# A change to a kernel

A Trainium2 kernel in raw Bass. Each change is traced through the code before it is run; then its result is given, and at the end why.

## The inputs

From the reference program:

~~~python
D_MODEL = 1024
BATCH = 1
SEQ = 256
DEPTH = 1
DEC_BATCH = 1
DEC_SEQ = 64
PAST_LEN = 512
CHUNK = 64
EPS = 1e-6
D_S5 = 512
S5_GROUP = 16
S5_GROUPS = D_S5 // S5_GROUP
S5_STATE = 64
ML_HEADS = 4
ML_HEAD_DIM = 128
D_ML = ML_HEADS * ML_HEAD_DIM
N_EXPERTS = 32
TOP_K = 4
D_FF = 1024
SWIGLU_LIMIT = 7.0
SWIGLU_ALPHA = 1.702
MOE_BLOCK = 128
D_IN = D_S5 + 4 * D_ML + 2 * ML_HEADS + 2 * D_MODEL
kernel_name = 'hybrid_s5_mlstm_moe_stream_step'
~~~

The reference program's inputs, by name, type and shape:

~~~text
x_prompt: float32 [1, 256, 1024]
x_sample: float32 [1, 64, 1024]
state_s5_re: float32 [1, 1, 32, 64]
state_s5_im: float32 [1, 1, 32, 64]
state_ml_C: float32 [1, 1, 4, 128, 128]
state_ml_n: float32 [1, 1, 4, 128]
state_ml_m: float32 [1, 1, 4]
norm_mix: float32 [1, 1024]
w_in: float32 [1, 1024, 4616]
b_ig: float32 [1, 4]
b_fg: float32 [1, 4]
s5_a_re: float32 [1, 32, 64]
s5_a_im: float32 [1, 32, 64]
s5_log_dt: float32 [1, 32]
s5_b_re: float32 [1, 32, 64, 16]
s5_b_im: float32 [1, 32, 64, 16]
s5_c_re: float32 [1, 32, 16, 64]
s5_c_im: float32 [1, 32, 16, 64]
s5_d: float32 [1, 512]
w_s5_glu: float32 [1, 512, 2048]
ml_gn: float32 [1, 512]
w_ml_out: float32 [1, 512, 1024]
w_out: float32 [1, 1024, 1024]
norm_moe: float32 [1, 1024]
w_router: float32 [1, 1024, 32]
b_router: float32 [1, 32]
w_gate_up: float32 [1, 32, 1024, 2048]
b_gate_up: float32 [1, 32, 2048]
w_down: float32 [1, 32, 1024, 1024]
b_down: float32 [1, 32, 1024]
norm_final: float32 [1024]
~~~

## The kernel

This version passes the check below. Parts that the changes do not touch are left out, as marked.

~~~python
from contextlib import ExitStack
import numpy as np
import concourse.bass as bass
from concourse import mybir
P = 128
ALU = mybir.AluOpType
ACT = mybir.ActivationFunctionType
AX_X = mybir.AxisListType.X
F32 = mybir.dt.float32
BF16 = mybir.dt.bfloat16
I32 = mybir.dt.int32
U32 = mybir.dt.uint32
D = 1024
DK = D // P
TP, TS = 256, 64
T = TP + TS
TILES = [(0, 128), (128, 128), (256, 64)]
CH = 64
NC = T // CH
NCP = TP // CH
DS5, S5G, S5C, S5P = 512, 32, 16, 64
NJ = S5G * S5P // P
H, HD = 4, 128
NE, TOPK, FF = 32, 4, 1024
FK = FF // P
SLOT = 64
MAXB = -(-T // SLOT)
EPS = 1e-6
LIMIT, ALPHA = 7.0, 1.702
D_IN = DS5 + 4 * H * HD + 2 * H + 2 * D
GATE0 = DS5 + 4 * H * HD
TWO_PI = 6.283185307179586
# ... lines 33 to 35 left out
PI_IN = 3.1415925
ROUND = 1.5 * 2 ** 23
C_ID, C_TRI, C_ONE, C_SLOT, C_EXP = 0, 128, 256, 384, 512
C_KEEP = 544
C_CAUSAL, C_PAR, C_HEAD, C_SEG = 544, 608, 610, 1122
C_ALL = C_SEG + T
CHUNK = 2048
RING = 16
GU_CHUNKS, DN_CHUNKS = DK, FK // 2
CHUNKS = GU_CHUNKS + DN_CHUNKS
TURN = 4
# ... lines 47 to 63 left out
def hybrid_stream_step(nc, a, out):
    with ExitStack() as ctx:
        def sb(name, shape, dt=F32):
            return ctx.enter_context(nc.sbuf_tensor(name, shape, dt))
        sems = {}
        def S(name):
            if name not in sems:
                sems[name] = ctx.enter_context(nc.semaphore(name))
            return sems[name]
        class Order:
            def __init__(self, eng, name):
                self.eng, self.sem, self.count = eng, S(name), 0
            def start(self, ins):
                self.count += 1
                ins.then_inc(self.sem, 1)
            def wait(self):
                self.eng.wait_ge(self.sem, self.count)
            def __call__(self, ins):
                self.start(ins)
                self.wait()
        FIRST = CHUNKS * CHUNK
        big = sb("big", [P, FIRST + 3 * DK * T + 4 * T])
        ring, after = big[:, 0:FIRST], big[:, FIRST:]
        m2 = sb("m2", [P, 12288])
        acc = sb("acc", [P, 3, D])
        uT = sb("uT", [P, 4, T])
        bg = sb("bg", [P, NE, 2, FK])
        cst = sb("cst", [P, C_KEEP])
# ... lines 92 to 98 left out
        psum = ctx.enter_context(nc.psum_tensor("psum", [P, 8, 512], F32))
        PJ = [psum[:, 0], psum[:, 1], psum[:, 4], psum[:, 5]]
        GU, DN, XB, PTB, CB = 0, 2, 4, 5, 6
        XT = (2, 6, 4)
        ident = cst[:, C_ID:C_ID + P]
        ones = cst[:, C_ONE:C_ONE + P]
        def flat(t):
            n = len(t.shape)
            if n == 2:
                return t[:, :]
            names = " ".join("abcde"[:n - 1])
            return t.rearrange(f"p {names} -> p ({names})")
        def cut(ap, *dims):
            names = "abcde"[:len(dims)]
            return ap.rearrange(f"p ({' '.join(names)}) -> p {' '.join(names)}", **dict(zip(names, dims)))
# ... lines 114 to 117 left out
            def __init__(self, buf, start=0, end=None):
                self.buf, self.at, self.end = buf, start, end or buf.shape[1]
            def take(self, *dims):
                n = int(np.prod(dims))
                self.at += n
                assert self.at <= self.end
                return cut(self.buf[:, self.at - n:self.at], *dims) if len(dims) > 1 else self.buf[:, self.at - n:self.at]
# ... lines 125 to 129 left out
        WORK = r.at
# ... lines 131 to 134 left out
        WORK_END = r.at
# ... lines 136 to 143 left out
        hn = w.take(H, HD)[0:CH]
        vw = w.take(H, HD + 1)[0:CH]
        w = Space(ring)
        stage = [(w.take(H, HD), w.take(HD)[0:H]) for _ in range(2)]
        stage5 = w.take(4, P)[0:NJ]
        w = Space(flat(gates[:, :, :, :]))
        prm = w.take(20, P)[0:NJ]
        (A_RE, A_IM, H0R, H0I, DAI, RED, MAG, COS, SIN, FR, FI, X0, X1, X2, DEN, LDT) = range(16)
        btmp = w.take(4, P)
        vecs = w.take(P)[0:16]
        c0n = w.take(H, P)
        n0n = w.take(P)[0:H]
        gS, gM = gates[:, 0], gates[:, 1]
        wr = cut(m2[:, 0:3 * CHUNK], 3, CHUNK)
        w = Space(m2, 3 * CHUNK)
        xn = w.take(3, D)
        w = Space(m2, 3 * CHUNK)
        ttmp = [w.take(NJ // 2, P), w.take(NJ // 2, P)]
        btmp2 = w.take(4, NJ, S5C)
        w = Space(m2, 3 * CHUNK)
        kn = w.take(NC, H, HD)[0:CH]
        WT_AT = w.at
        wt = w.take(H, NC, CH)[0:CH]
        cn = w.take(2, H, HD + 1)
        cn0 = w.take(H, HD + 1)
        gtmp = [m2[:, m2.shape[1] - T:], m2[:, WT_AT:WT_AT + T]]
        vn = cut(flat(acc[:, :, :])[0:CH, 0:NC * H * (HD + 1)], NC, H, HD + 1)
        w = Space(m2, 0, 3 * CHUNK)
        gus = w.take(2 * 512)
        hb = w.take(FK, 2, SLOT)
        osb = w.take(2 * 512)
        xeT, sg, hT = w.take(DK, SLOT), w.take(FK, SLOT), w.take(FK, SLOT)
        pb = cut(w.take(96).bitcast(BF16), 3, SLOT)
        pw = w.take(3, P)
        pt = w.take(T)
        cur = w.take(6)
        w = Space(m2, 3 * CHUNK)
        parts = cut(w.take(3 * 3 * D // 2).bitcast(BF16), 3, 3, D)
        nmb = w.take(D)
        rest = cut(m2[:, CHUNK:CHUNK + 3 * D], 3, D)
        square2 = cut(m2[:, 0:3 * D], 3, D)
        bd3 = cut(w.take(D // 2).bitcast(BF16), 1, D)[0:3 * NE, 0]
        nfb = nmb
        sel = cut(flat(uT[:, :, :])[:, 0:NE * SLOT // 2].bitcast(BF16), NE, SLOT)[0:3 * NE]
        bdn = flat(oT[:, :, :])[0:3 * NE, 0:D]
        w = Space(flat(gates[:, :, :, :]), DK * T)
        xm01 = w.take(2, D)
        xm = [xm01[:, 0], xm01[:, 1], flat(gates[:, :, :, :])[:, 0:D]]
        brt = flat(oT[:, :, :])[:, D:D + NE]
        wrt = cut(flat(uT[:, :, :])[:, D:4 * T], DK, NE)
        w = Space(sm)
        pcol = w.take(7, NJ)
        M_FR, M_FI, M_MAG, M_COS, M_SIN, M_H0R, M_H0I = range(7)
        fin = w.take(4, NJ)
        wcol = w.take(3, NC, H)[0:CH]
        dec = w.take(H, NC)
        bns, mv = w.take(H, 6), w.take(H, 2)
        den = w.take(2 * H)
        bcol = w.take(2)
        top = [(w.take(NE), w.take(8), w.take(8).bitcast(U32), w.take(16)) for _ in TILES]
        msk = w.take(3, NE)
        tk = w.take(NE)
        (R_IG, R_LF, R_B, R_M, R_A, R_AL, R_WI, R_WE) = range(8)
        rows = [oT[0:H, k, :] for k in range(4)]
        rows += [flat(cn)[0:H, k * T:(k + 1) * T] for k in range(3)]
        rows.insert(R_M, rm[:, :])
        def by_chunk(k):
            return cut(rows[k], NC, CH)
        x_rows = [a["x_prompt"][0, 0:128, :], a["x_prompt"][0, 128:256, :], a["x_sample"][0, :, :]]
        y_rows = [out[0][0, 0:128, :], out[0][0, 128:256, :], out[1][0, :, :]]
        w_in = a["w_in"][0].rearrange("(k p) n -> p k n", p=P)
        w_glu = a["w_s5_glu"][0].rearrange("(k p) n -> p k n", p=P)
        w_ml = a["w_ml_out"][0].rearrange("(k p) n -> p k n", p=P)
        w_out = a["w_out"][0].rearrange("(k p) n -> p k n", p=P)
        groups = []
        for g in range(18):
            c = 256 * g if g < 10 else GATE0 + 2 * H + 256 * (g - 10)
            groups.append([(DK, 0, w_in[:, :, c:c + 256])])
        for g in range(4):
            groups.append([(4, 0, w_glu[:, :, 256 * g:256 * g + 256]),
                           (4, 256, w_glu[:, :, D + 256 * g:D + 256 * g + 256])])
        for g in range(2):
            groups.append([(4, 0, w_ml[:, :, 512 * g:512 * g + 512])])
        for g in range(4):
            groups.append([(DK, 0, w_out[:, :, 256 * g:256 * g + 256])])
        landed, total = [], [0, 0, 0]
        for g, dmas in enumerate(groups):
            total[g % 3] += 16 * len(dmas)
            landed.append(total[g % 3])
        G_IN, G_GLU, G_ML, G_OUT = 0, 18, 22, 24
        T_GLU, T_ML, T_OUT = 36, 52, 60
        T_FOUR = 36
        def bank(j):
            return PJ[j % 2] if j < T_FOUR else PJ[j % 4]
        SETUP_BIAS, SETUP_STATE, SETUP_C, SETUP_B = 1, 2, 3, 4
        S5_AT, ML_AT = 9, 27
        plan = {j: [] for j in range(T_ML)}
        for j, step in ((2, "s5_columns"), (3, "gate_rows"), (3, "tables"), (4, "biases"), (4, "state_in"), (5, "c_matrix"),
                        (6, "b_matrix"), (7, "row_factors"), (8, "row_columns")):
            plan[j].append((step, 0))
        for h in range(H):
            plan[9 + h].append(("decay_matrix", h))
        for j in range(NJ + 2):
            if j < NJ:
                plan[S5_AT + j].append(("s5_in", j))
            if j >= 2:
                plan[S5_AT + j].append(("s5_out", j - 2))
        for c in range(NC):
            plan[17 + c].append(("natural", c))
        for h in range(H):
            plan[22 + h].append(("scores", h))
        for c in range(NC):
            plan[ML_AT + 2 * c].append(("chunk", c))
            plan[ML_AT + 2 * c].append(("group_root", c))
            plan[ML_AT + 2 * c + (2 if c < NCP else 3)].append(("turn", c))
        plan[38] += [("states_out", 0)]
        plan[40] += [("states_out", 1), ("s5_out_states", 0)]
        for j in plan:
            plan[j].sort(key=lambda s: s[0] == "chunk")
        def by_tile(x):
            return x.rearrange("(j g) s -> j (g s)", g=2)
        block = ctx.enter_context(nc.Block())
        def slot(r, c):
            return (r * CHUNKS + c) % RING
        def loads(turn_, r, c):
            return turn_ * (TURN * CHUNKS // RING) + (r * CHUNKS + c) // RING + 1
        def expert_chunk(eng, turn_, r, c):
            e, k = turn_ * TURN + r, slot(r, c)
            dst = big[:, k * CHUNK:(k + 1) * CHUNK]
            if c < GU_CHUNKS:
                src = a["w_gate_up"][0, bass.ds(e, 1), c * P:(c + 1) * P, :].rearrange("a p n -> p (a n)")
            else:
                row = 2 * (c - GU_CHUNKS) * P
                src = a["w_down"][0, bass.ds(e, 1), row:row + 2 * P, :].rearrange("a (k p) n -> p (a k) n", p=P)
                dst = cut(dst, 2, D)
            eng.dma_start(dst, src).then_inc(S(f"w_landed{k}"), 16)
        @block.sync
        def _(sp):
            for i, (t0, n) in enumerate(TILES):
                sp.dma_start(acc[0:n, i, :], x_rows[i]).then_inc(S(f"x_landed{i}"), 16)
            sp.dma_start(cst[:, :], a["consts"][:, 0:C_KEEP]).then_inc(S("cst_landed"), 16)
            sp.dma_start(vecs[0:8, :], a["norm_mix"][0].rearrange("(k p) -> k p", p=P)).then_inc(S("vecs_landed"), 16)
            sp.dma_start(vecs[8:12, :], a["s5_d"][0].rearrange("(k p) -> k p", p=P)).then_inc(S("vecs_landed"), 16)
            sp.dma_start(vecs[12:16, :], a["ml_gn"][0].rearrange("(k p) -> k p", p=P)).then_inc(S("vecs_landed"), 16)
            for g, dmas in enumerate(groups):
                if g >= 3:
                    sp.wait_ge(S("group_used"), g - 2)
                for kk, c0, src in dmas:
                    dst = cut(wr[:, g % 3], kk, CHUNK // kk)[:, :, c0:c0 + src.shape[2]]
                    sp.dma_start(dst, src).then_inc(S(f"slot_landed{g % 3}"), 16)
                if g == 0:
                    for n, x in ((A_RE, a["s5_a_re"][0]), (A_IM, a["s5_a_im"][0]), (H0R, a["state_s5_re"][0, 0]), (H0I, a["state_s5_im"][0, 0])):
                        sp.dma_start(prm[:, n, :], by_tile(x)).then_inc(S("prm_landed"), 16)
                    sp.dma_start(prm[:, LDT, 0:2], a["s5_log_dt"][0].rearrange("(j g) -> j g", g=2)).then_inc(S("prm_landed"), 16)
                if g == 23:
                    sp.wait_ge(S("hT_read"), NC)
                    sp.wait_ge(S("cn_ready"), NC)
                    sp.wait_ge(S("co_read"), 4)
                    for i, (t0, n) in enumerate(TILES):
                        sp.dma_start(acc[0:n, i, :], x_rows[i]).then_inc(S("res_landed"), 16)
                    sp.dma_start(nmb, a["norm_moe"][0:1, :].to_broadcast([P, D])).then_inc(S("res_landed"), 16)
                if g == 25:
                    sp.wait_ge(S("pj_done"), T_OUT)
                    sp.dma_start(brt, a["b_router"][0:1, :].to_broadcast([P, NE])).then_inc(S("wrt_landed"), 16)
                    for q in range(3):
                        sp.dma_start(bdn[q * NE:(q + 1) * NE, :], a["b_down"][0]).then_inc(S("bdn_landed"), 16)
                if g == 23:
                    sp.wait_ge(S("pj_done"), T_ML)
                    sp.dma_start(wrt, a["w_router"][0].rearrange("(k p) e -> p k e", p=P)).then_inc(S("wrt_landed"), 16)
                if g >= 24:
                    sp.wait_ge(S("states_stored"), 160)
                    for c in range((g - 24) * 3, (g - 23) * 3):
                        expert_chunk(sp, 0, 0, c)
            sp.wait_ge(S("xm_ready"), 3)
            sp.dma_start(nfb, a["norm_final"].rearrange("(a d) -> a d", a=1).to_broadcast([P, D])).then_inc(S("nfb_landed"), 16)
            sp.wait_ge(S("parts_ready"), 1)
            sp.wait_ge(S("rest"), 3)
            sp.wait_ge(S("logits"), 3)
            for c in range(RING - CHUNKS):
                expert_chunk(sp, 0, 1, c)
            sp.wait_ge(S("cum_ready"), 1)
            def load_expert(turn_, r, peeled=False):
                e = turn_ * TURN + r
                if r != 1 or not peeled:
                    before = sp.value_load(cum[0:1, bass.ds(e - 1, 1)], min_val=0, max_val=NE * MAXB)
                    for c in range(RING - CHUNKS):
                        sp.wait_ge(S("chunks_used"), before * CHUNKS + (c + 2 * CHUNKS - RING + 1))
                        expert_chunk(sp, turn_, r, c)
                before = sp.value_load(cum[0:1, bass.ds(e, 1)], min_val=1, max_val=NE * MAXB)
                for c in range(RING - CHUNKS, CHUNKS):
                    sp.wait_ge(S("chunks_used"), before * CHUNKS + (c + CHUNKS - RING + 1))
                    expert_chunk(sp, turn_, r, c)
            for r in range(1, TURN):
                load_expert(0, r, peeled=True)
            with sp.Fori(1, NE // TURN) as turn_:
                for r in range(TURN):
                    load_expert(turn_, r)
            for i, (t0, n) in enumerate(TILES):
                sp.wait_ge(S("y_ready"), i + 1)
                sp.dma_start(y_rows[i], acc[0:n, i, :]).then_inc(S("y_stored"), 16)
            sp.wait_ge(S("y_stored"), 48)
        @block.tensor
        def _(pe):
            def turn(dst, src, n):
                return pe.transpose(dst, src, ident[0:n, 0:n])
            def head(h, n):
                c = C_HEAD - C_KEEP + h * P
                return cst2[0:H, c:c + n]
            def last_read(j):
                return j // 2 if j < T_FOUR + 2 else j // 2 - 1
            def project(j, g, kk, rhs, col):
                pe.wait_ge(S(f"slot_landed{g % 3}"), landed[g])
                if j >= 2:
                    pe.wait_ge(S(f"pj_free{j % 2}"), last_read(j))
                w = cut(wr[:, g % 3], kk, CHUNK // kk)
                for k in range(kk):
                    mm = pe.matmul(bank(j)[:, 0:T], w[:, k, col:col + P], rhs[:, k, :], start=(k == 0), stop=(k == kk - 1))
                mm.then_inc(S("pj_done"), 1)
            def group_used(j):
                pe.wait_ge(S("pj_done"), j + 1)
                pe.sem_inc(S("group_used"), 1)
            def s5_columns(_):
                pe.wait_ge(S("prm_ready"), 1)
                for n, k in enumerate((FR, FI, MAG, COS, SIN, H0R, H0I)):
                    mm = turn(psum[:, 2, n * NJ:(n + 1) * NJ], prm[:, k, :], NJ)
                mm.then_inc(S("prmT"), 1)
            def gate_rows(_):
                pe.wait_ge(S("wg_landed"), 32)
                for k in range(DK):
                    mm = pe.matmul(psum[0:36, 5, 0:T], wg[:, k, :], xnT[:, k, :], start=(k == 0), stop=(k == DK - 1))
                mm.then_inc(S("gate_mm"), 1)
            def biases(_):
                pe.wait_ge(S("btmp_landed"), 16)
                for q in range(4):
                    mm = turn(psum[:, 3, q * P:(q + 1) * P], btmp[:, q, :], P)
                mm.then_inc(S("setup_turned"), 1)
            def state_in(_):
                pe.wait_ge(S("c0_landed"), 32)
                for h in range(H):
                    turn(psum[:, 6, h * P:(h + 1) * P], c0n[:, h, :], P)
                turn(psum[:, 7, 0:H], n0n, H).then_inc(S("setup_turned"), 1)
            def c_matrix(_):
                pe.wait_ge(S("cpad_ready"), 1)
                pe.wait_ge(S("setup_read"), SETUP_STATE)
                for k in range(2):
                    for q in range(4):
                        mm = turn(psum[:, 6 + k, q * P:(q + 1) * P], flat(cpad[:, k, q]), P)
                mm.then_inc(S("setup_turned"), 1)
            def b_matrix(_):
                pe.wait_ge(S("bpad_ready"), 1)
                pe.wait_ge(S("setup_read"), SETUP_C)
                for k in range(2):
                    for q in range(4):
                        mm = turn(psum[:, 6 + k, q * P:(q + 1) * P], flat(bpad[:, k, 4 * q:4 * q + 4]), P)
                mm.then_inc(S("setup_turned"), 1)
            def row_columns(_):
                pe.wait_ge(S("rows_ready"), 1)
                pe.wait_ge(S("pcol_ready"), 1)
                pe.wait_ge(S("setup_read"), SETUP_BIAS)
                for n, k in enumerate((R_WI, R_WE, R_M)):
                    for c in range(NC):
                        o = (n * NC + c) * H
                        turn(psum[0:CH, 2, o:o + H], by_chunk(k)[:, c, :], H)
                for h in range(H):
                    mm = pe.matmul(psum[:, 3, h * NC:(h + 1) * NC], head(h, P), by_chunk(R_WI)[:, :, CH - 1], start=True, stop=True)
                mm.then_inc(S("cols_mm"), 1)
            def decay_matrix(h):
                if h == 0:
                    pe.wait_ge(S("setup_read"), SETUP_B)
                if h >= 2:
                    pe.wait_ge(S("dm_read"), h - 1)
                b = 6 + h % 2
                pe.matmul(psum[0:CH, b, 0:T], head(h, CH), rows[R_AL], start=True, stop=False, skip_group_check=True)
                for c in range(NC):
                    mm = pe.matmul(psum[0:CH, b, c * CH:(c + 1) * CH], by_chunk(R_A)[:, c, :], head(h, CH),
                                   start=False, stop=(c == NC - 1), skip_group_check=True)
                mm.then_inc(S("dm_done"), 1)
            def s5_in(j):
                if j == 0:
                    pe.wait_ge(S("cols_ready"), 1)
                    pe.wait_ge(S("u_ready"), 1)
                else:
                    pe.wait_ge(S("bu_read"), j)
                for k in range(2):
                    mm = pe.matmul(psum[:, 2 + k, 0:T], btz[:, k, j, :], uT[:, j // 4, :], start=True, stop=True)
                mm.then_inc(S("bu_done"), 1)
            def s5_out(j):
                q, t = j % 4, j // 4
                pe.wait_ge(S("h_ready"), j + 1)
                if q == 0 and t > 0:
                    pe.wait_ge(S("y_read"), t)
                for k in range(2):
                    mm = pe.matmul(psum[32 * q:32 * q + 32, 4, 0:T], ctt[:, k, t, 32 * q:32 * q + 32], hh[:, j % 2, k, :],
                                   start=(k == 0), stop=(k == 1))
                mm.then_inc(S("y_done"), 1)
            def natural(c):
                for n, src in enumerate((kT, vT)):
                    i = 2 * c + n
                    if i == 0:
                        pe.wait_ge(S("qkv_ready"), 1)
                        pe.wait_ge(S("dm_read"), 4)
                    if i >= 2:
                        pe.wait_ge(S("nat_read"), i - 1)
                    for h in range(H):
                        mm = turn(psum[0:CH, 6 + i % 2, h * P:(h + 1) * P], src[:, h, c * CH:(c + 1) * CH], P)
                    mm.then_inc(S("nat_done"), 1)
            def scores(h):
                if h == 0:
                    pe.wait_ge(S("nat_read"), 2 * NC)
                if h >= 2:
                    pe.wait_ge(S("st_ready"), h - 1)
                for c in range(NC):
                    mm = pe.matmul(psum[0:CH, 6 + h % 2, c * CH:(c + 1) * CH], kT[:, h, c * CH:(c + 1) * CH],
                                   qT[:, h, c * CH:(c + 1) * CH], start=True, stop=True)
                mm.then_inc(S("sc_done"), 1)
            def two(b, h, n):
                return psum[0:n, b + h // 2, (h % 2) * (HD + 1):(h % 2 + 1) * (HD + 1)]
# ... lines 461 to 486 left out
            def turn_chunk(c):
                pe.wait_ge(S("hn_ready"), c + 1)
                for h in range(H):
                    mm = turn(psum[:, 2, h * CH:(h + 1) * CH], hn[:, h, :], CH)
                mm.then_inc(S("hT_done"), 1)
            def states_out(s):
                pe.wait_ge(S("cn_ready"), NC)
                if s == 1:
                    pe.wait_ge(S("co_read"), 2)
                for h in range(H):
                    turn(psum[:, 6, h * P:(h + 1) * P], cn[:, s, h, 0:HD], P)
                turn(psum[0:H, 7, 0:P], cn[:, s, :, HD], P).then_inc(S("co_done"), 1)
            def s5_out_states(_):
                pe.wait_ge(S("fin_ready"), 2 * NJ)
                pe.wait_ge(S("hT_read"), NC)
                for n in range(4):
                    mm = turn(psum[0:NJ, 2, n * P:(n + 1) * P], fin[:, n, :], P)
                mm.then_inc(S("finT"), 1)
            steps = dict(s5_columns=s5_columns, gate_rows=gate_rows, biases=biases, state_in=state_in,
                         c_matrix=c_matrix, b_matrix=b_matrix, row_columns=row_columns, decay_matrix=decay_matrix,
                         s5_in=s5_in, s5_out=s5_out, natural=natural, scores=scores, chunk=chunk, turn=turn_chunk,
                         states_out=states_out, s5_out_states=s5_out_states)
            pe.wait_ge(S("cst_landed"), 16)
            pe.wait_ge(S("vecs_landed"), 48)
# ... lines 511 to 518 left out
            for j in range(T_GLU):
# ... lines 520 to 522 left out
                if j == 2:
                    pe.wait_ge(S("cst2_landed"), 16)
                for step, i in plan[j]:
                    if step in steps:
                        steps[step](i)
            pe.wait_ge(S("gelu_ready"), 4)
            for i in range(16):
                j = T_GLU + i
                if j == T_FOUR + 2:
                    pe.wait_ge(S("num_read"), NC)
                project(j, G_GLU + i // 4, 4, uT, (i % 4 // 2) * P + (i % 2) * 256)
                if i % 4 == 3:
                    group_used(j)
                for step, n in plan[j]:
                    if step in steps:
                        steps[step](n)
# ... lines 539 to 546 left out
            for g in range(G_OUT, G_OUT + 4):
                pe.wait_ge(S(f"slot_landed{g % 3}"), landed[g])
                for i, (t0, n) in enumerate(TILES):
                    pe.wait_ge(S(f"pj_free{j % 2}"), last_read(j))
                    for k in range(DK):
                        mm = pe.matmul(bank(j)[0:n, 0:256], gS[:, k, t0:t0 + n], cut(wr[:, g % 3], DK, 256)[:, k, :],
                                       start=(k == 0), stop=(k == DK - 1))
                    mm.then_inc(S("pj_done"), 1)
                    j += 1
                group_used(j - 1)
            def rows_turned(i):
                t0, n = TILES[i]
                pe.wait_ge(S("xm_ready"), i + 1)
                for k in range(DK):
                    mm = turn(psum[:, XT[i] + k // 4, (k % 4) * P:(k % 4) * P + n], xm[i][0:n, k * P:(k + 1) * P], n)
                mm.then_inc(S("xmT"), 1)
            def logits(i):
                t0, n = TILES[i]
                pe.wait_ge(S("xmT_ready"), i + 1)
                for k in range(DK):
                    mm = pe.matmul(psum[0:n, i, 0:NE], xnT[:, k, t0:t0 + n], wrt[:, k, :],
                                   start=(k == 0), stop=(k == DK - 1))
                mm.then_inc(S("logits"), 1)
# ... lines 570 to 586 left out
            def gather(g):
                pe.wait_ge(S("p_ready"), g + 1)
                for k in range(DK):
                    for i in range(3):
                        for q in range(3):
                            mm = pe.matmul(psum[:, XB, k * SLOT:(k + 1) * SLOT], parts[:, q, i, k * P:(k + 1) * P], pb[:, i, :],
                                           start=(i == 0 and q == 0), stop=(i == 2 and q == 2))
                mm.then_inc(S("gathered"), 1)
            def combine(g, k):
                i, hf = k // 2, k % 2
                t0, n = TILES[i]
                if k == 0:
                    pe.wait_ge(S("osb_ready"), 2 * g + 2)
                    pe.wait_ge(S("pt_ready"), g + 1)
                pe.wait_ge(S("added"), 6 * g + k + 1)
                pe.matmul(psum[0:n, CB + hf, :], pt[:, t0:t0 + n], osb[:, hf * 512:(hf + 1) * 512],
                          start=True, stop=True).then_inc(S("combined"), 1)
            pe.wait_ge(S("sel_ready"), 3)
            pe.wait_ge(S("parts_ready"), 4)
            gather(0)
            pe.wait_ge(S("cum_ready"), 1)
            def expert(turn_, r):
                e = turn_ * TURN + r
                first = pe.value_load(cum[0:1, bass.ds(e, 1)], min_val=0, max_val=NE * MAXB)
                end = pe.value_load(cum[0:1, bass.ds(e + 1, 1)], min_val=1, max_val=NE * MAXB)
                with pe.Fori(first, end) as g:
                    pe.wait_ge(S("xe_ready"), g + 1)
                    pe.wait_ge(S("gus_ready"), 2 * g + 2)
                    for c in range(GU_CHUNKS):
                        pe.wait_ge(S(f"w_landed{slot(r, c)}"), 16 * loads(turn_, r, c))
                        for hf in range(2):
                            for gu in range(2):
                                base = slot(r, c) * CHUNK + gu * FF + hf * 512
                                mm = pe.matmul(psum[64 * gu:64 * gu + 64, GU + hf, :], xeT[:, c, :], big[:, base:base + 512],
                                               start=(c == 0), stop=(c == GU_CHUNKS - 1))
                        mm.then_inc(S("chunks_used"), 1)
                        if 1 <= c <= 4:
                            combine(g, c - 1)
                    combine(g, 4)
                    combine(g, 5)
                    pe.wait_ge(S("pw_ready"), g + 1)
                    for i, (t0, n) in enumerate(TILES):
                        mm = turn(psum[:, PTB, t0:t0 + n], pw[0:n, i, :], n)
                    mm.then_inc(S("pt_done"), 1)
                    pe.wait_ge(S("gus_ready"), 2 * g + 4)
                    pe.wait_ge(S("osb_ready"), 2 * g + 2)
                    for m in range(FK):
                        mm = turn(psum[:, DN + m // 4, (m % 4) * P:(m % 4 + 1) * P], gus[:, m * P:(m + 1) * P], P)
                        if m % 4 == 3:
                            mm.then_inc(S("turned"), 1)
                    gather(g + 1)
                    pe.wait_ge(S("biased"), 2 * g + 2)
                    for hf in range(2):
                        pe.matmul(psum[0:SLOT, DN + hf, :], sel[:, bass.ds(e, 1), :].rearrange("p o s -> p (o s)"),
                                  bd3[:, hf * 512:(hf + 1) * 512], start=True, stop=False, skip_group_check=True)
                    pe.wait_ge(S("hT_ready"), 2 * g + 2)
                    for c in range(DN_CHUNKS):
                        k_down = slot(r, GU_CHUNKS + c)
                        pe.wait_ge(S(f"w_landed{k_down}"), 16 * loads(turn_, r, GU_CHUNKS + c))
                        for hf in range(2):
                            for k in range(2):
                                base = k_down * CHUNK + k * D + hf * 512
                                mm = pe.matmul(psum[64 * k:64 * k + 64, DN + hf, :], hT[:, 2 * c + k, :], big[:, base:base + 512],
                                               start=(c == 0 and k == 1), stop=(c == DN_CHUNKS - 1), skip_group_check=True)
                        mm.then_inc(S("chunks_used"), 1)
            with pe.Fori(0, NE // TURN) as turn_:
                for r in range(TURN):
                    expert(turn_, r)
            blocks = pe.value_load(cum[0:1, NE:NE + 1], min_val=1, max_val=NE * MAXB)
            for k in range(6):
                combine(blocks, k)
        @block.scalar
        def _(act):
            do = Order(act, "act_order")
            for i, (t0, n) in enumerate(TILES):
                act.wait_ge(S(f"x_landed{i}"), 16)
                nc.scalar.activation(xn[0:n, i, :], acc[0:n, i, :], ACT.Square, accum_out=st[0:n, i:i + 1]).then_inc(S("ss"), 1)
                act.wait_ge(S("ms"), i + 1)
                nc.scalar.activation(st[0:n, 6 + i:7 + i], st[0:n, 3 + i:4 + i], ACT.Sqrt).then_inc(S("rms"), 1)
            act.wait_ge(S("wg_zero"), 1)
            act.dma_start(wg[:, :, 0:H], w_in[:, :, GATE0:GATE0 + H]).then_inc(S("wg_landed"), 16)
            act.dma_start(wg[:, :, 32:32 + H], w_in[:, :, GATE0 + H:GATE0 + 2 * H]).then_inc(S("wg_landed"), 16)
            act.dma_start(cst2, a["consts"][:, C_KEEP:C_ALL]).then_inc(S("cst2_landed"), 16)
            for k, x in enumerate((a["s5_c_re"][0], a["s5_c_im"][0])):
                act.dma_start(cnat[:, k], x.rearrange("g c s -> (g c) s").rearrange("(q r) s -> r q s", r=P)).then_inc(S("cnat_landed"), 16)
            for k, x in enumerate((a["s5_b_re"][0], a["s5_b_im"][0])):
                act.dma_start(bnat[:, k], x.rearrange("g s c -> (g s) c").rearrange("(j r) c -> r j c", r=P)).then_inc(S("bnat_landed"), 16)
            act.dma_start(bcol[0:H, 0:1], a["b_ig"][0].rearrange("(h o) -> h o", o=1)).then_inc(S("bcol_landed"), 16)
            act.dma_start(bcol[32:32 + H, 0:1], a["b_fg"][0].rearrange("(h o) -> h o", o=1)).then_inc(S("bcol_landed"), 16)
            act.dma_start(bcol[0:H, 1:2], a["state_ml_m"][0, 0].rearrange("(h o) -> h o", o=1)).then_inc(S("bcol_landed"), 16)
            act.dma_start(btmp, a["b_gate_up"][0].rearrange("e (m p) -> (e m) p", p=P).rearrange("(q r) p -> r q p", r=P)).then_inc(S("btmp_landed"), 16)
            act.dma_start(c0n, a["state_ml_C"][0, 0].rearrange("h v k -> v h k")).then_inc(S("c0_landed"), 16)
            act.dma_start(n0n, a["state_ml_n"][0, 0]).then_inc(S("c0_landed"), 16)
            act.wait_ge(S("prm_landed"), 80)
            nc.scalar.activation(prm[:, LDT, 2:4], prm[:, LDT, 0:2], ACT.Exp).then_inc(S("dt_ready"), 1)
            act.wait_ge(S("dar"), 1)
            nc.scalar.activation(prm[:, MAG, :], prm[:, X0, :], ACT.Exp).then_inc(S("sincos"), 1)
            act.wait_ge(S("reduced"), 1)
            nc.scalar.activation(prm[:, SIN, :], prm[:, RED, :], ACT.Sin).then_inc(S("sincos"), 1)
            nc.scalar.activation(prm[:, COS, :], prm[:, X2, :], ACT.Sin).then_inc(S("sincos"), 1)
            def evac(j, dst, func=ACT.Copy, scale=1.0):
                act.wait_ge(S("pj_done"), j + 1)
                nc.scalar.activation(dst, bank(j)[:, 0:T], func, scale=scale).then_inc(S(f"pj_free{j % 2}"), 1)
            def publish(j, name):
                act.wait_ge(S("pj_free0"), j // 2 + 1)
                act.wait_ge(S("pj_free1"), (j + 1) // 2)
                act.sem_inc(S(name), 1)
            def gate_rows(_):
                act.wait_ge(S("gate_mm"), 1)
                act.wait_ge(S("bcol_landed"), 48)
                do(nc.scalar.activation(rows[R_IG], psum[0:H, 5, 0:T], ACT.Identity, bias=bcol[0:H, 0:1]))
                do(nc.scalar.activation(rows[R_LF], psum[32:32 + H, 5, 0:T], ACT.Identity, bias=bcol[32:32 + H, 0:1]))
                act.sem_inc(S("gate_rows"), 1)
                act.wait_ge(S("fabs"), 1)
                do(nc.scalar.activation(rows[R_A], rows[R_B], ACT.Exp, scale=-1.0))
                nc.scalar.activation(rows[R_AL], rows[R_A], ACT.Ln, bias=1.0).then_inc(S("softplus"), 1)
            def biases(_):
                act.wait_ge(S("setup_turned"), SETUP_BIAS)
                nc.scalar.copy(flat(bg[:, :, :, :]), psum[:, 3, :]).then_inc(S("setup_read"), 1)
            def state_in(_):
                act.wait_ge(S("setup_turned"), SETUP_STATE)
                do(nc.scalar.copy(cn0[:, :, 0:HD], cut(psum[:, 6, :], H, HD)))
                nc.scalar.copy(cn0[:, :, HD], psum[:, 7, 0:H]).then_inc(S("setup_read"), 1)
            def c_matrix(_):
                act.wait_ge(S("setup_turned"), SETUP_C)
                do(nc.scalar.copy(flat(ctt[:, 0]), psum[:, 6, :]))
                nc.scalar.mul(flat(ctt[:, 1]), psum[:, 7, :], -1.0).then_inc(S("setup_read"), 1)
            def b_matrix(_):
                act.wait_ge(S("setup_turned"), SETUP_B)
                act.wait_ge(S("btz_zero"), 1)
                for k in range(2):
                    for q in range(4):
                        s = slice(32 * q, 32 * q + 32)
                        do(nc.scalar.copy(btz[s, k, q:NJ:4, :], cut(psum[s, 6 + k, :], 4, P)))
                act.sem_inc(S("setup_read"), 1)
            def row_factors(_):
                act.wait_ge(S("wexp"), 1)
                do(nc.scalar.activation(rows[R_WI], rows[R_WI], ACT.Exp))
                nc.scalar.activation(rows[R_WE], rows[R_WE], ACT.Exp).then_inc(S("rows_ready"), 1)
            def row_columns(_):
                act.wait_ge(S("cols_mm"), 1)
                do(nc.scalar.copy(wcol[:, 0:2], cut(psum[0:CH, 2, 0:2 * NC * H], 2, NC, H)))
                do(nc.scalar.activation(wcol[:, 2], cut(psum[0:CH, 2, 2 * NC * H:3 * NC * H], NC, H), ACT.Exp, scale=-1.0))
                nc.scalar.copy(flat(dec), psum[:, 3, 0:H * NC]).then_inc(S("cols_ready"), 1)
            def decay_matrix(h):
                act.wait_ge(S("dm_read"), h + 1)
                nc.scalar.activation(wt[:, h], wt[:, h], ACT.Exp).then_inc(S("wt_ready"), 1)
            def natural(c):
                for i in (2 * c, 2 * c + 1):
                    act.wait_ge(S("nat_done"), i + 1)
                    if i == 1:
                        act.wait_ge(S("vn_ones"), 1)
                    dst = kn[:, c] if i % 2 == 0 else vn[:, c, :, 0:HD]
                    nc.scalar.copy(dst, cut(psum[0:CH, 6 + i % 2, :], H, HD)).then_inc(S("nat_read"), 1)
            def group_root(c):
                act.wait_ge(S("var_ready"), c + 1)
                nc.scalar.activation(den[0:CH, H:2 * H], den[0:CH, 0:H], ACT.Sqrt).then_inc(S("std_ready"), 1)
            def states_out(s):
                act.wait_ge(S("co_done"), s + 1)
                nc.scalar.copy(flat(stage[s][0]), psum[:, 6, :]).then_inc(S("co_read"), 1)
                nc.scalar.copy(stage[s][1], psum[0:H, 7, 0:P]).then_inc(S("co_read"), 1)
                act.wait_ge(S("co_read"), 2 * s + 2)
                o = 4 + 5 * s
                act.dma_start(out[o][0, 0].rearrange("h v k -> v h k"), stage[s][0]).then_inc(S("states_stored"), 16)
                act.dma_start(out[o + 1][0, 0], stage[s][1]).then_inc(S("states_stored"), 16)
                last = (TP if s == 0 else T) - 1
                act.dma_start(out[o + 2][0, 0].rearrange("(h o) -> h o", o=1), rows[R_M][:, last:last + 1]).then_inc(S("states_stored"), 16)
            def s5_out_states(_):
                act.wait_ge(S("finT"), 1)
                do(nc.scalar.copy(stage5, cut(psum[0:NJ, 2, :], 4, P)))
                for n, o in enumerate((2, 3, 7, 8)):
                    act.dma_start(by_tile(out[o][0, 0]), stage5[:, n, :]).then_inc(S("states_stored"), 16)
            steps = dict(gate_rows=gate_rows, biases=biases, state_in=state_in, c_matrix=c_matrix, b_matrix=b_matrix,
                         row_factors=row_factors, row_columns=row_columns, decay_matrix=decay_matrix, natural=natural,
                         group_root=group_root, states_out=states_out, s5_out_states=s5_out_states)
            for j in range(T_GLU):
                if j < 4:
                    evac(j, uT[:, j, :])
                elif j < 8:
                    evac(j, qT[:, j - 4, :], scale=HD ** -0.5)
                elif j < 12:
                    evac(j, kT[:, j - 8, :])
                elif j < 16:
                    evac(j, vT[:, j - 12, :])
                elif j < 20:
                    if j == 16:
                        act.wait_ge(S("dm_done"), H)
                    evac(j, oT[:, j - 16, :], ACT.Sigmoid)
                elif j < 28:
                    evac(j, gS[:, j - 20, :], ACT.Sigmoid)
                else:
                    evac(j, gM[:, j - 28, :], ACT.Sigmoid)
                if j == 3:
                    publish(j, "u_ready")
                if j == 15:
                    publish(j, "qkv_ready")
                if j == 35:
                    publish(j, "gates_ready")
                if j == 30:
                    for q in range(4):
                        act.wait_ge(S("y_read"), q + 1)
                        nc.scalar.activation(uT[:, q, :], uT[:, q, :], ACT.Gelu_apprx_tanh).then_inc(S("gelu_ready"), 1)
                for step, n in plan[j]:
                    if step in steps:
                        steps[step](n)
            for i in range(16):
                j = T_GLU + i
                if i % 2 == 1:
                    if i == 3:
                        act.wait_ge(S("a_done"), NC)
                    if i > 3:
                        act.wait_ge(S("glu_done"), i // 2 - 1)
                    evac(j, gtmp[i // 2 % 2], ACT.Sigmoid)
                for step, n in plan[j]:
                    if step in steps:
                        steps[step](n)
            act.wait_ge(S("mix_ready"), 8)
            for q in range(3):
                r32 = slice(q * NE, (q + 1) * NE)
                nc.scalar.copy(sel[r32], ident[r32, r32][:, :, None].to_broadcast([NE, NE, SLOT])).then_inc(S("sel_ready"), 1)
            def middle(i, n):
                act.wait_ge(S("rest"), i + 1)
                nc.scalar.copy(parts[0:n, 1, i, :], rest[0:n, i, :]).then_inc(S("mid_ready"), 1)
            act.wait_ge(S("zeros_set"), 1)
            def root_table():
                do(nc.scalar.activation(st[0:1, 12:13], ones[0:1, 0:1], ACT.Sqrt))
            root_table()
            def root(i):
                n = TILES[i][1]
                act.wait_ge(S("x1_ready"), i + 1)
                nc.scalar.activation(rest[0:n, i, :], acc[0:n, i, :], ACT.Square, accum_out=st[0:n, i:i + 1]).then_inc(S("ss"), 1)
                act.wait_ge(S("ms"), 4 + i)
                nc.scalar.activation(st[0:n, 6 + i:7 + i], st[0:n, 3 + i:4 + i], ACT.Sqrt).then_inc(S("rms"), 1)
            root(0)
            for i, (t0, n) in enumerate(TILES):
                if i == 1:
                    root(1)
                    root(2)
                act.wait_ge(S("xm_ready"), i + 1)
                nc.scalar.copy(parts[0:n, 0, i, :], xm[i][0:n, :]).then_inc(S("hi_ready"), 1)
                if i > 0:
                    middle(i - 1, P)
            middle(2, TS)
            for i, (t0, n) in enumerate(TILES):
                act.wait_ge(S("top_ready"), i + 1)
                _, t8, _, f8 = (x[0:n] for x in top[i])
                nc.scalar.activation(f8[:, 4:8], t8[:, 0:4], ACT.Exp, bias=f8[:, 8:9], accum_out=f8[:, 9:10]).then_inc(S("top_exp"), 1)
            act.wait_ge(S("cum_ready"), 1)
            with act.Fori(0, NE) as e:
                first = act.value_load(cum[0:1, bass.ds(e, 1)], min_val=0, max_val=NE * MAXB)
                end = act.value_load(cum[0:1, bass.ds(e + 1, 1)], min_val=1, max_val=NE * MAXB)
                with act.Fori(first, end) as g:
                    act.wait_ge(S("chunks_used"), CHUNKS * g + (CHUNKS + GU_CHUNKS))
                    act.wait_ge(S("turned"), 2 * g + 2)
                    for hf in range(2):
                        nc.scalar.copy(gus[:, hf * 512:(hf + 1) * 512], psum[:, GU + hf, :]).then_inc(S("gus_ready"), 1)
                    for hf in range(2):
                        act.wait_ge(S("clamped"), 2 * g + hf + 1)
                        nc.scalar.activation(sg[:, 4 * hf:4 * hf + 4, :], hb[:, 4 * hf:4 * hf + 4, 0, :], ACT.Sigmoid,
                                             scale=ALPHA).then_inc(S("sg_ready"), 1)
                    act.wait_ge(S("chunks_used"), CHUNKS * g + 2 * CHUNKS)
                    act.wait_ge(S("combined"), 6 * g + 6)
                    for hf in range(2):
                        nc.scalar.copy(osb[:, hf * 512:(hf + 1) * 512], psum[:, DN + hf, :]).then_inc(S("osb_ready"), 1)
            root_table()
            for i, (t0, n) in enumerate(TILES):
                act.wait_ge(S("acc_ready"), i + 1)
                nc.scalar.activation(square2[0:n, i, :], acc[0:n, i, :], ACT.Square, accum_out=st[0:n, i:i + 1]).then_inc(S("ss"), 1)
                act.wait_ge(S("ms"), 7 + i)
                nc.scalar.activation(st[0:n, 6 + i:7 + i], st[0:n, 3 + i:4 + i], ACT.Sqrt).then_inc(S("rms"), 1)
            act.wait_ge(S("states_stored"), 160)
        def angles(eng, do, part):
# ... lines 859 to 877 left out
        def _(pool):
# ... lines 879 to 912 left out
            def chunk(c):
                if c == 0:
                    pool.wait_ge(S("nat_read"), 2 * NC)
                    pool.wait_ge(S("vn_ones"), 1)
                    pool.wait_ge(S("cols_ready"), 1)
                    pool.wait_ge(S("y_done"), NJ)
                else:
                    pool.wait_ge(S("u_done"), c)
                nc.gpsimd.tensor_tensor(vw, vn[:, c], wcol[:, 1, c, :][:, :, None].to_broadcast([CH, H, HD + 1]),
                                        ALU.mult).then_inc(S("vw_ready"), 1)
            steps = dict(s5_in=s5_in, chunk=chunk)
            for j in range(T_ML):
                for step, n in plan[j]:
                    if step in steps:
                        steps[step](n)
# ... lines 928 to 947 left out
            def first_rest(i):
                n = TILES[i][1]
                pool.wait_ge(S("hi_ready"), i + 1)
                nc.gpsimd.tensor_tensor(rest[0:n, i, :], xm[i][0:n, :], parts[0:n, 0, i, :], ALU.subtract).then_inc(S("rest"), 1)
# ... lines 952 to 993 left out
        def _(dve):
            v = nc.vector
            do = Order(dve, "dve_order")
            def inverse_rms(i, n, k):
                dve.wait_ge(S("ss"), 3 * k + i + 1)
                v.tensor_scalar(st[0:n, 3 + i:4 + i], st[0:n, i:i + 1], 1.0 / D, EPS, ALU.mult, ALU.add).then_inc(S("ms"), 1)
                dve.wait_ge(S("rms"), 3 * k + i + 1)
                do(v.reciprocal(st[0:n, 9 + i:10 + i], st[0:n, 6 + i:7 + i]))
                return st[0:n, 9 + i:10 + i]
# ... lines 1003 to 1013 left out
            def q(k):
                return prm[:, k, :]
# ... lines 1016 to 1060 left out
            def tables(_):
                angles(v, do, 0)
                dve.sem_inc(S("table_ready"), 1)
            def gate_rows(_):
                dve.wait_ge(S("gate_rows"), 1)
                R = rows
# ... lines 1067 to 1081 left out
            def state_in(_):
                pass
            def decay_matrix(h):
                dve.wait_ge(S("dm_done"), h + 1)
                mask = cst2[0:CH, C_CAUSAL - C_KEEP:C_CAUSAL - C_KEEP + CH][:, None, :].to_broadcast([CH, NC, CH])
                v.tensor_tensor(wt[:, h], cut(psum[0:CH, 6 + h % 2, 0:T], NC, CH), mask, ALU.add).then_inc(S("dm_read"), 1)
# ... lines 1088 to 1110 left out
            def s5_out(j):
                t = j // 4
                if j % 4 == 3:
                    dve.wait_ge(S("y_done"), j + 1)
                    do(v.scalar_tensor_tensor(out=uT[:, t, :], in0=uT[:, t, :], scalar=vc[:, 8 + t:9 + t], in1=psum[:, 4, 0:T],
                                              op0=ALU.mult, op1=ALU.add))
                    dve.sem_inc(S("y_read"), 1)
            def scores(h):
                dve.wait_ge(S("sc_done"), h + 1)
                dve.wait_ge(S("wt_ready"), h + 1)
                v.tensor_tensor(flat(wt[:, h]), psum[0:CH, 6 + h % 2, 0:T], flat(wt[:, h]), ALU.mult).then_inc(S("st_ready"), 1)
            def pairs(ap):
                return ap.rearrange("p (b h) v -> p b h v", b=2)
            def banks(b, n):
                return psum[0:n, b:b + 2, 0:2 * (HD + 1)].rearrange("p b (h v) -> p b h v", h=2)
# ... lines 1126 to 1170 left out
            def turn(c):
                dve.wait_ge(S("hT_done"), c + 1)
                for h in range(H):
                    o = oT[:, h, c * CH:(c + 1) * CH]
                    do.start(v.scalar_tensor_tensor(out=o, in0=psum[:, 2, h * CH:(h + 1) * CH], scalar=vc[:, 12 + h:13 + h],
                                                    in1=o, op0=ALU.mult, op1=ALU.mult))
                do.wait()
                dve.sem_inc(S("hT_read"), 1)
            steps = dict(s5_columns=s5_columns, gate_rows=gate_rows, tables=tables, decay_matrix=decay_matrix,
                         s5_in=s5_in, s5_out=s5_out, scores=scores, chunk=chunk, turn=turn)
            def glu(p):
                j = T_GLU + 2 * p
                if p == 0:
                    dve.wait_ge(S("gates_ready"), 1)
                dve.wait_ge(S("pj_done"), j + 1)
                dve.wait_ge(S("pj_free1"), j // 2 + 1)
                sg_ = gtmp[p % 2]
                v.tensor_tensor(sg_, bank(j)[:, 0:T], sg_, ALU.mult).then_inc(S("pj_free0"), 1)
                dve.wait_ge(S("pj_free0"), j // 2 + 1)
                v.tensor_tensor(gS[:, p, :], gS[:, p, :], sg_, ALU.mult).then_inc(S("glu_done"), 1)
            for j in range(T_ML):
                for step, n in plan[j]:
                    if step in steps:
                        steps[step](n)
# ... lines 1195 to 1197 left out
            for i in range(DK):
                j = T_ML + i
                dve.wait_ge(S("pj_done"), j + 1)
                if i > 1:
                    dve.wait_ge(S("mix_ready"), i - 1)
                v.tensor_tensor(gtmp[i % 2], bank(j)[:, 0:T], gM[:, i, :], ALU.mult).then_inc(S(f"pj_free{j % 2}"), 1)
                dve.wait_ge(S(f"pj_free{j % 2}"), j // 2 + 1)
                v.tensor_tensor(gS[:, i, :], gS[:, i, :], gtmp[i % 2], ALU.add).then_inc(S("mix_ready"), 1)
            dve.wait_ge(S("res_landed"), 64)
            def turned_rows(i):
                t0, n = TILES[i]
                dve.wait_ge(S("xmT"), i + 1)
                src = cut(flat(psum[:, XT[i]:XT[i] + 2, :]), DK, P)[:, :, 0:n]
                v.tensor_copy(xnT[:, :, t0:t0 + n], src).then_inc(S("xmT_ready"), 1)
            def residual(gg, i):
                n = TILES[i][1]
                j = T_OUT + 3 * gg + i
                dve.wait_ge(S("pj_done"), j + 1)
                x = acc[0:n, i, 256 * gg:256 * gg + 256]
                v.tensor_tensor(x, x, bank(j)[0:n, 0:256], ALU.add).then_inc(S(f"pj_free{j % 2}"), 1)
                dve.wait_ge(S(f"pj_free{j % 2}"), j // 2 + 1)
            for gg in range(3):
                for i in range(3):
# ... lines 1221 to 1236 left out
            def of(i):
                n = TILES[i][1]
                return [n] + [x[0:n] for x in top[i]]
# ... lines 1240 to 1284 left out
            for i, (t0, n) in enumerate(TILES):
# ... lines 1286 to 1289 left out
                for k in range(TOPK):
                    dst = tk[0:n, :] if k else lg
                    do(v.tensor_scalar(dst, exps[0:n, :], f8[:, k:k + 1], f8[:, 11 + k:12 + k], ALU.is_equal, ALU.mult))
                    if k:
                        do(v.tensor_tensor(lg if k < TOPK - 1 else tab[0:n, :, 3 + i], lg, tk[0:n, :], ALU.add))
            dve.sem_inc(S("gates_tab"), 1)
            def x_columns(g):
                dve.wait_ge(S("gathered"), g + 2)
                v.tensor_copy(flat(xeT), psum[:, XB, :]).then_inc(S("xe_ready"), 1)
            def add(g, k):
                i, hf = k // 2, k % 2
                n = TILES[i][1]
                dve.wait_ge(S("combined"), 6 * g + (k + 1))
                x = acc[0:n, i, hf * 512:(hf + 1) * 512]
                v.tensor_tensor(x, x, psum[0:n, CB + hf, :], ALU.add).then_inc(S("added"), 1)
# ... lines 1305 to 1333 left out
            def last_adds(i):
                add(blocks, 2 * i)
                add(blocks, 2 * i + 1)
                dve.wait_ge(S("added"), 6 * blocks + (2 * i + 4))
                dve.sem_inc(S("acc_ready"), 1)
# ... lines 1339 to 1346 left out
_INS = ["x_prompt", "x_sample", "state_s5_re", "state_s5_im", "state_ml_C", "state_ml_n", "state_ml_m",
# ... lines 1348 to 1350 left out
_STATES = [(1, 1, S5G, S5P), (1, 1, S5G, S5P), (1, 1, H, HD, HD), (1, 1, H, HD), (1, 1, H)]
_OUTS = [(1, TP, D), (1, TS, D)] + _STATES + _STATES
def kernel(**inputs):
# ... lines 1354 to 1359 left out
    for name in _INS + ["consts"]:
        x = shape_constants() if name == "consts" else _np.ascontiguousarray(inputs[name])
        arrays[f"in_{name}_dram"] = x
        args[name] = nc.dram_tensor(f"in_{name}_dram", x.shape, _mybir.dt.from_np(x.dtype), kind="ExternalInput").ap()
    outs = [nc.dram_tensor(f"out_{i}_dram", s, F32, kind="ExternalOutput").ap() for i, s in enumerate(_OUTS)]
# ... lines 1365 to 1368 left out
~~~

## The check

Each version is built for the chip and then run in the instruction-level simulator with its race detector on. The run must end, and the outputs must be finite and agree with the reference within bounds. A version can fail by a data race, a semaphore race, a deadlock, NaN or inf, wrong values, a read of memory that it has not written, or a refusal by the build. The simulator fills memory that was never written with NaN and refuses most reads of bytes that still belong to an earlier tile.

## Change 1, to the kernel above

~~~diff
--- before.py
+++ after.py
@@ -236,7 +236,7 @@
         def bank(j):
             return PJ[j % 2] if j < T_FOUR else PJ[j % 4]
         SETUP_BIAS, SETUP_STATE, SETUP_C, SETUP_B = 1, 2, 3, 4
-        S5_AT, ML_AT = 9, 27
+        S5_AT, ML_AT = 11, 29
         plan = {j: [] for j in range(T_ML)}
         for j, step in ((2, "s5_columns"), (3, "gate_rows"), (3, "tables"), (4, "biases"), (4, "state_in"), (5, "c_matrix"),
                         (6, "b_matrix"), (7, "row_factors"), (8, "row_columns")):
@@ -256,8 +256,8 @@
             plan[ML_AT + 2 * c].append(("chunk", c))
             plan[ML_AT + 2 * c].append(("group_root", c))
             plan[ML_AT + 2 * c + (2 if c < NCP else 3)].append(("turn", c))
-        plan[38] += [("states_out", 0)]
-        plan[40] += [("states_out", 1), ("s5_out_states", 0)]
+        plan[40] += [("states_out", 0)]
+        plan[42] += [("states_out", 1), ("s5_out_states", 0)]
         for j in plan:
             plan[j].sort(key=lambda s: s[0] == "chunk")
         def by_tile(x):
@@ -681,12 +681,14 @@
             nc.scalar.activation(prm[:, LDT, 2:4], prm[:, LDT, 0:2], ACT.Exp).then_inc(S("dt_ready"), 1)
             act.wait_ge(S("dar"), 1)
             nc.scalar.activation(prm[:, MAG, :], prm[:, X0, :], ACT.Exp).then_inc(S("sincos"), 1)
+            def evac(j, dst, func=ACT.Copy, scale=1.0):
+                act.wait_ge(S("pj_done"), j + 1)
+                nc.scalar.activation(dst, bank(j)[:, 0:T], func, scale=scale).then_inc(S(f"pj_free{j % 2}"), 1)
+            evac(0, uT[:, 0, :])
+            evac(1, uT[:, 1, :])
             act.wait_ge(S("reduced"), 1)
             nc.scalar.activation(prm[:, SIN, :], prm[:, RED, :], ACT.Sin).then_inc(S("sincos"), 1)
             nc.scalar.activation(prm[:, COS, :], prm[:, X2, :], ACT.Sin).then_inc(S("sincos"), 1)
-            def evac(j, dst, func=ACT.Copy, scale=1.0):
-                act.wait_ge(S("pj_done"), j + 1)
-                nc.scalar.activation(dst, bank(j)[:, 0:T], func, scale=scale).then_inc(S(f"pj_free{j % 2}"), 1)
             def publish(j, name):
                 act.wait_ge(S("pj_free0"), j // 2 + 1)
                 act.wait_ge(S("pj_free1"), (j + 1) // 2)
@@ -760,7 +762,9 @@
                          row_factors=row_factors, row_columns=row_columns, decay_matrix=decay_matrix, natural=natural,
                          group_root=group_root, states_out=states_out, s5_out_states=s5_out_states)
             for j in range(T_GLU):
-                if j < 4:
+                if j < 2:
+                    pass
+                elif j < 4:
                     evac(j, uT[:, j, :])
                 elif j < 8:
                     evac(j, qT[:, j - 4, :], scale=HD ** -0.5)
~~~

### Trace

1. The hunks, in order.
- `S5_AT, ML_AT` go from 9, 27 to 11, 29. This moves the S5 steps (banks 2, 3, 4) and the mLSTM chunk, group_root and turn steps.
- `states_out` moves from 38/40 to 40/42 and `s5_out_states` from 40 to 42 (banks 6, 7, 2).
- On ACT, `evac` is defined earlier. `evac(0)` and `evac(1)` run between the MAG exponential and the `reduced` wait (banks 0, 1; `uT[:, 0:2]`; `pj_free0/1`).
- The ACT loop passes for j < 2.

2. The new plan. NJ = 32*64/128 = 16 and NC = 5. `s5_in(0)` sits at 11, `s5_in(15)` at 26, `s5_out(0)` at 13, `s5_out(15)` at 28. Chunks sit at 29, 31, 33, 35, 37. Turns sit at 31, 33, 35, 37, and `turn(4)` at 29+8+3 = 40. All keys are below T_ML = 52.

3. Do S5 and chunk still stay apart in banks 2 to 4? `s5_out(15)` is issued at 28 and `chunk(0)` at 29, the same gap as 26 and 27. Pool's chunk 0 still has `pool.wait_ge(S("y_done"), NJ)`. The PE and DVE chunk bodies are left out. The spacing is preserved.

4. Does Gelu at j = 30 wait on something now behind it? It needs `y_read` 4, from DVE's `s5_out(15)` in plan[28]. PE issues that at 28, needing only evacuations up to 26 for project(28). ACT has finished `group_root(0)` at 29, which needs DVE chunk 0, itself after plan[28]. No cycle. Gelu overwrites `uT` only after `y_read`, and the S5 matmuls that read it precede `y_done`.

5. Is the four-bank phase safe? From j = 38, bank(38) = psum bank 4. Before it stands `if j == T_FOUR + 2: pe.wait_ge(S("num_read"), NC)`. Chunk 4 is now in plan[37], issued by PE after project(37), so it precedes the wait by one trip. Had it been at 38, PE would have blocked itself. Projects 36 and 37 use banks 0 and 1, waiting for `pj_free` 18, met by evac(34) and evac(35).

6. Can ACT and DVE cross at 37? ACT does `evac(37, gtmp[0])`, then `group_root(4)`. evac(37) needs only `pj_done` 38, which PE gives before plan[37]. DVE `glu(0)` needs `pj_done` 37, `gates_ready` and `pj_free1` >= 19, which is evac(37), so it cannot block on chunk 4 in either order. The DVE call site of glu is left out.

7. Does evac(37), now possibly ahead of chunk 4, trample live data? In m2, kn covers 6144 to 8704, wt to 9984, cn to 11016, cn0 to 11532. gtmp[0] is 11968 to 12288 and is free of all four. gtmp[1] covers 8704 to 9024, inside wt. Its first write, at j = 39, is held by `act.wait_ge(S("a_done"), NC)`.

8. The tail. PE `turn(4)` at 40 needs `hn_ready` 5. DVE reaches its own turn after at most the early glu steps, which need projects 36 to 39, all issued before plan[40]. project(40) needs `pj_free0` 19, from glu(0). `states_out(0)` follows at 40 and `states_out(1)` at 42. The latter waits for `co_read` 2, which ACT gives at 40. `s5_out_states` waits for `hT_read` 5 before bank 2.

9. Can SP starve PE? At g = 23 it waits for `hT_read` 5, `cn_ready` 5 and `co_read` 4. Group 23 itself was gated by `group_used` 21, reached after j = 47, past 42. Closed. Expert loads over the `stage` areas still wait for `states_stored` 160.

10. Do delayed S5 steps expose aliases? natural(0) at 17 writes kn over ttmp. PE has by then passed `s5_out(4)`, whose `h_ready` needs the table work. The gates evacuations over prm start at 20 and oT at 16, with `s5_out` starting at 13, still before both. wt over btmp2 (8192 to 9216) is held by `setup_read` SETUP_B in the unchanged decay step.

11. Early evacuations: could ACT wait for project(0) while project(0) waits for the Sin results? PE needs `slot_landed` and xnT. The ACT RMS roots precede this point. The xnT producer is in left-out lines; nothing printed ties it to `sincos`. `reduced` also comes from elsewhere and waits for no evacuation in print. The increments remain in order: evac(0) gives `pj_free0` 1, evac(1) gives `pj_free1` 1, and evac(2) gives 2. `publish(3)` asks 2 and 2, still right. `sincos` keeps the order MAG, SIN, COS. project(2) and (3) may simply start sooner.

12. Is each evacuation done exactly once, with the name defined? Yes: `if j < 2: pass` drops the duplicates, and plan[0] and plan[1] are empty. `bank` is defined outside. `uT` slices 0 and 1 are first written here, before every printed reader: `u_ready` still follows j = 3.

13. Weighing. No fault is found. The riskiest access is project(38) into bank 4 right after chunk 4, closed by the `num_read` NC wait. The remaining risk is the hidden order of the xnT producer against `sincos`, which would deadlock. The forecast is a pass.

Verdict before the run: it passes the check (chance of passing: 83 in 100).

### Result

The version passed the check. It also gave the right result on a Trainium2 chip.

## Why change 1 passed

A near version deadlocked:

~~~text
DeadlockException: Deadlock detected!
simulate(): machine quiescent with 23 timeline(s) still parked — deadlock:
  core 0 I-1469: parked on SemWait { wait: SyncWait { sync_type: semaphore, id: 178, ant_name: Some("vw_ready"), wait_mode: sem_ge_imm, wait_value: Some(1), wait_reg: None }, receive_overhead_ns: 12 }
  core 0 I-3277: parked on SemWait { wait: SyncWait { sync_type: semaphore, id: 227, ant_name: Some("var_ready"), wait_mode: sem_ge_imm, wait_value: Some(1), wait_reg: None }, receive_overhead_ns: 8 }
[cut]
~~~

From that version to this one:

~~~diff
--- before.py
+++ after.py
@@ -237,5 +237,5 @@
             return PJ[j % 2] if j < T_FOUR else PJ[j % 4]
         SETUP_BIAS, SETUP_STATE, SETUP_C, SETUP_B = 1, 2, 3, 4
-        S5_AT, ML_AT = 11, 27
+        S5_AT, ML_AT = 11, 29
         plan = {j: [] for j in range(T_ML)}
         for j, step in ((2, "s5_columns"), (3, "gate_rows"), (3, "tables"), (4, "biases"), (4, "state_in"), (5, "c_matrix"),
@@ -257,6 +257,6 @@
             plan[ML_AT + 2 * c].append(("group_root", c))
             plan[ML_AT + 2 * c + (2 if c < NCP else 3)].append(("turn", c))
-        plan[38] += [("states_out", 0)]
-        plan[40] += [("states_out", 1), ("s5_out_states", 0)]
+        plan[40] += [("states_out", 0)]
+        plan[42] += [("states_out", 1), ("s5_out_states", 0)]
         for j in plan:
             plan[j].sort(key=lambda s: s[0] == "chunk")
~~~

The rule comes from the code: PE runs its plan in order, so every `s5_out` must be issued before the first step that needs Pool's `chunk(0)`. Pool's `chunk(0)` holds `pool.wait_ge(S("y_done"), NJ)` with NJ = 16, and only then increments `vw_ready`.

With `S5_AT` = 11, `s5_out(15)` lies in plan[28]. In this version `ML_AT` = 29 puts `chunk(0)` one trip later. All 16 `y_done` increments are therefore issued before PE reaches its chunk.

In the near version `ML_AT` stayed 27. The sort puts `chunk` last within plan[27], so `s5_out(14)` still ran and `y_done` could reach 15. `s5_out(15)` stood behind the chunk. Pool waited for 16, and I-1469, likely PE's `chunk(0)`, parked on `vw_ready` >= 1. I-3277 parked on `var_ready` >= 1, which fits ACT's `group_root(0)`, starved by the same stall. The message names no engines and is cut, and PE's chunk body is left out, so those placements are likely.

The kernel before the change had 9 and 27, with `s5_out(15)` in plan[26]. The line `S5_AT, ML_AT = 11, 29` restores that order. At the far end `chunk(4)` is in plan[37], before PE's `num_read` wait at j = 38.

The trace in hindsight. The forecast was right. Step 3 decided it: it placed `s5_out(15)` at 28 and `chunk(0)` at 29 and quoted Pool's `y_done` wait. It did not say what a later `s5_out(15)` would cause, namely `y_done` stuck at 15 with PE parked on its chunk. The last step instead ranked `project(38)` and its `num_read` wait as the riskiest place.

Steps 3, 5 and 6 rested partly on left-out chunk bodies, steps 6 and 8 on the unprinted call site of `glu`, and step 11 on the unprinted producer of xnT. The pass settles the doubt of step 11: the early evacuations do not deadlock against `sincos`.

To carry over. When a change shifts one of two step series in a per-engine plan, recompute the last trip of the first series against the first trip of the second. Check that no engine is made to wait, through another engine, for an increment that its own later step must give.
